# A change to a kernel

A Trainium2 kernel in raw Bass. Each change is traced through the code before it is run; then its result is given, and at the end why.

## The inputs

From the reference program:

~~~python
D_MODEL = 1024
BATCH = 1
SEQ = 1024
DEPTH = 1
DEC_BATCH = 8
DEC_SEQ = 4
PAST_LEN = 8192
PAGE_SIZE = 128
HEAD_DIM = 64
N_HEADS = 8
D_ATTN = N_HEADS * HEAD_DIM
D_CONV = D_MODEL - D_ATTN
CONV_WIDTH = 3
WINDOWS = (128, 512, 2048)
DILATIONS = (1, 4, 16)
MAX_WINDOW = max(WINDOWS)
Q_BLOCK = 128
D_IN = 3 * D_ATTN + 3 * D_CONV
D_FF = -(-8 * D_MODEL // (3 * 256)) * 256
RMS_EPS = 1e-6
ATTN_SCALE = HEAD_DIM ** -0.5
NEG_INF = -1e30
kernel_name = "hymba_longnet_shortconv_step"
_drawn_inputs = setup_inputs
def setup_inputs(seed: int = 0) -> dict:
    key = jax.random.key(seed)
    ks = jax.random.split(key, 16)
    f32 = jnp.float32
    n_buf = min(MAX_WINDOW, PAST_LEN)
    def nrm(k, shape, scale):
        return jax.random.normal(k, shape, f32) * scale
    return {
        'x_prompt': nrm(ks[0], (BATCH, SEQ, D_MODEL), 1.0),
        'x_sample': nrm(ks[1], (DEC_BATCH, DEC_SEQ, D_MODEL), 1.0),
        'state_attn_k': nrm(ks[2], (DEPTH, DEC_BATCH, n_buf, N_HEADS, HEAD_DIM), 1.0),
        'state_attn_v': nrm(ks[3], (DEPTH, DEC_BATCH, n_buf, N_HEADS, HEAD_DIM), 1.0),
        'state_conv': nrm(ks[4], (DEPTH, DEC_BATCH, CONV_WIDTH - 1, D_CONV), 1.0),
        'norm_mix_g': 1.0 + nrm(ks[5], (DEPTH, D_MODEL), 0.01),
        'w_in': nrm(ks[6], (DEPTH, D_MODEL, D_IN), D_MODEL ** -0.5),
        'w_conv': nrm(ks[7], (DEPTH, CONV_WIDTH, D_CONV), CONV_WIDTH ** -0.5),
        'w_out': nrm(ks[8], (DEPTH, D_ATTN + D_CONV, D_MODEL), (D_ATTN + D_CONV) ** -0.5),
        'norm_ffn_g': 1.0 + nrm(ks[9], (DEPTH, D_MODEL), 0.01),
        'w_gate': nrm(ks[10], (DEPTH, D_MODEL, D_FF), D_MODEL ** -0.5),
        'w_up': nrm(ks[11], (DEPTH, D_MODEL, D_FF), D_MODEL ** -0.5),
        'w_down': nrm(ks[12], (DEPTH, D_FF, D_MODEL), D_FF ** -0.5),
        'norm_final_g': 1.0 + nrm(ks[13], (D_MODEL,), 0.01),
    }
def setup_inputs(seed=0):
    import zlib
    import numpy as np
    out = dict(_drawn_inputs(seed))
    spreads = {}
    factors = {'norm_mix_g': 3.827,
     'norm_ffn_g': 39.864,
     'norm_final_g': 30.028,
     'state_attn_k': 2.942,
     'state_attn_v': 3.572}
    for name, (base, spread) in spreads.items():
        noise = np.random.default_rng([zlib.crc32(name.encode()), seed]).standard_normal(out[name].shape)
        drawn = base * np.exp(spread * noise) if base else spread * noise
        out[name] = __import__('jax').numpy.asarray(drawn.astype(out[name].dtype))
    for name, factor in factors.items():
        out[name] = (out[name] * factor).astype(out[name].dtype)
    return out
~~~

## The kernel

This version passes the check below. Parts that the changes do not touch are left out, as marked.

~~~python
from contextlib import ExitStack
import numpy as np
import concourse.bass as bass
from concourse import mybir
F32 = mybir.dt.float32
F32R = mybir.dt.float32r
I32 = mybir.dt.int32
I16 = mybir.dt.int16
ALU = mybir.AluOpType
ACT = mybir.ActivationFunctionType
AX = mybir.AxisListType
P = 128
D = 1024
KT = D // P
PROMPT = 1024
NB, NT = 8, 4
SAMP = NB * NT
TOK = PROMPT + SAMP
NC = 3
CH = TOK // NC
HEADS, HD = 8, 64
DA = HEADS * HD
PAST = 2048
FF = 2816
GROUPS = FF // (2 * P)
EPS = 1e-6
LN2, LN3 = float(np.log(2.0)), float(np.log(3.0))
MASKED = -1e30
SLOPE = [2.0 ** -(h + 1) for h in range(HEADS)]
FAR = 1536
KEYS = 4 * FAR // 16 + PAST - FAR
KBLK = KEYS // P
ROW = KEYS + SAMP
HALF = ROW // 2
QK_UNITS, V_UNITS, CONV_UNITS, OUT_UNITS, FFN_UNITS = 8, 4, 12, 8, 6 * GROUPS
UNITS = QK_UNITS + V_UNITS + CONV_UNITS + OUT_UNITS + FFN_UNITS
# ... lines 37 to 39 left out
RING = 3
STAGE = 2
PROWS = 4
QK_JOBS = QK_UNITS * NC
VT = PROMPT // P + 1
V_JOBS = 2 * VT
CONV_JOBS = CONV_UNITS * NC
IN_JOBS = QK_JOBS + V_JOBS + CONV_JOBS
def f32(ap):
    return ap.bitcast(F32)
def build(nc, xT, w, gains, taps, conv_state, state_k, state_v, yT, kT, v_out, conv_tail):
    with ExitStack() as ctx:
        def sb(name, shape, dt=F32):
            return ctx.enter_context(nc.sbuf_tensor(name, shape, dt))
        def sem(name):
            return ctx.enter_context(nc.semaphore(name))
# ... lines 56 to 62 left out
        with nc.sbuf_tensor("v_buf", [P, 2, 2048], F32) as v_buf:
# ... lines 64 to 92 left out
        with nc.sbuf_tensor("resid", [P, KT * TOK], F32) as resid:
# ... lines 94 to 126 left out
        ps = ctx.enter_context(nc.psum_tensor("ps", [P, 8, 512], F32))
        qk_d = nc.dram_tensor("qk_d", [8, P, 2, TOK], F32).ap()
        v_d = nc.dram_tensor("v_d", [HEADS, P, KT, P], F32).ap()
# ... lines 130 to 165 left out
        def norm_slot(which, i):
            return sq6[i % 6] if which == 0 else out32[:, 2 + i % 2, :]
        def cols(c):
            return slice(CH * c, CH * (c + 1))
        @block.sync
        def _(sp):
            def unit(u, slot=None):
                if slot is not None or u >= STAGE:
                    sp.wait_ge(w_split, 2 * (u - STAGE) + 2)
                s = u % STAGE if slot is None else slot
                sp.dma_start(w_stage[:, s, :], w[u]).then_inc(w_in[s], 16)
# ... lines 177 to 184 left out
            def load_keys(m):
                b, hp = divmod(m, 4)
                if m >= 2:
                    sp.wait_ge(s_scored, m - 1)
                sp.dma_start(k_ring[m % 2][:, :, SAMP * (1 - b):SAMP * (1 - b) + KEYS],
                             state_k[hp, :, 4 * b:4 * b + 4, :]).then_inc(k_ld[m % 2], 16)
            def load_values(n):
                b, i = divmod(n, KBLK)
                if n >= 2:
                    sp.wait_ge(s_pv, n - 1)
                sp.dma_start(v_ring[n % 2], state_v[i, :, 4 * b:4 * b + 4, :]).then_inc(v_ld[n % 2], 16)
            for u in range(QK_UNITS):
# ... lines 197 to 205 left out
                if u in FIRST_KEYS_BEHIND:
                    sp.wait_ge(y_done, NC * KT)
                    load_keys(FIRST_KEYS_BEHIND.index(u))
            for i in range(V_JOBS):
                j, vb, tt = QK_JOBS + i, i // VT, i % VT
# ... lines 211 to 222 left out
                if i in SCORES_BEHIND:
                    load_keys(SCORES_BEHIND.index(i) + 2)
            unit(15)
            sp.wait_ge(job_done, QK_JOBS + V_JOBS)
# ... lines 227 to 251 left out
            def load_head(hh, tile):
                r = slice(HD * hh, HD * hh + HD)
                s = st_in[hh]
                for half in range(2):
                    d = slice(HD * half, HD * half + HD)
                    sp.dma_start(f32(st_q[hh][d]), qk_d[tile, r, half, 0:PROMPT]).then_inc(s, 16)
                    sp.dma_start(f32(st_khi[hh][d]), qk_d[4 + tile, r, 0, 0:PROMPT]).then_inc(s, 16)
                    sp.dma_start(f32(st_klo[hh][d]), qk_d[4 + tile, r, 1, 0:PROMPT]).then_inc(s, 16)
                sp.dma_start(f32(st_v[hh]), v_d[2 * tile + hh]).then_inc(s, 16)
# ... lines 261 to 291 left out
        def _(pool):
# ... lines 293 to 297 left out
            def split(u, slot, stage, arrived, released, hi=None, lo=None):
                pool.wait_ge(w_in[stage], arrived)
                if released is not None:
                    pool.wait_ge(job_done, released)
                    pool.tensor_tensor(gate_cell[:, 0:1], ones[:, 0:1], ones[:, 0:1], ALU.mult)
                hi, lo = (w_hi[:, slot, :], w_lo[:, slot, :]) if hi is None else (hi, lo)
                pool.tensor_copy(hi, w_stage[:, stage, :]).then_inc(w_split, 1)
                pool.wait_ge(w_split, 2 * u + 1)
                pool.tensor_tensor(lo, w_stage[:, stage, :], f32(hi), ALU.subtract).then_inc(w_split, 1)
            def straight(u):
                if u in (CONV0 - 1, FFN0 + 3, UNITS - 1):
                    split(u, None, u % STAGE, 16 * (u // STAGE + 1), None, last_hi, last_lo)
                    return
                before = FFN0 if u == FFN0 + 6 else u - RING
                split(u, u % RING, u % STAGE, 16 * (u // STAGE + 1), jobs_through(before) if u >= RING else None)
# ... lines 313 to 328 left out
            def conv_low(p):
                pool.wait_ge(conv_hi, p + 1)
                pool.tensor_tensor(pair_lo[:, p, :], acc_c, f32(pair_hi[:, p, :]), ALU.subtract).then_inc(conv_lo, 1)
            for u in range(3, OUT0 + 1):
                straight(u)
                if u >= CONV0 + 5 and (u - CONV0 - 5) % 3 == 0:
                    conv_low((u - CONV0 - 5) // 3)
            conv_low(3)
            def normalise(it, s):
                it, back, s = lagged(it, s)
                n = P * (s % KT + 1)
                if s % KT >= POOL_TILE:
                    pool.wait_ge(rec_done, 16 * it + s + 1 - 16 * back)
                    pool.tensor_tensor(prow[s % PROWS][:, 0:n], prow[s % PROWS][:, 0:n],
                                       row_rec[:, s % 4:s % 4 + 1].broadcast_to([P, n]),
                                       ALU.mult).then_inc(pool_normed, 1)
            def tick(it, s, first=False, last=False):
                if in_range(s - 1, first, last):
                    normalise(it, s - 1)
# ... lines 348 to 353 left out
            def hidden_low(it, u):
                g, half = lows_behind(u)
                if g is None:
                    return
                for i in range(NC * half, NC * half + NC):
                    f, c = divmod(i, NC)
                    pool.wait_ge(hid_hi, 12 * it + 6 * g + i + 1)
                    pool.tensor_tensor(pair_lo[:, 2 * (g % 2) + f, cols(c)], silu[:, f, cols(c)],
                                       f32(pair_hi[:, 2 * (g % 2) + f, cols(c)]), ALU.subtract).then_inc(hid_lo, 1)
# ... lines 363 to 383 left out
        def _(pe):
            def unit_ready(u):
                pe.wait_ge(w_split, 2 * u + 2)
            def three_pass(out, unit_slot, k, wcols, rhs_hi, rhs_lo, first, last):
                w = (last_hi, last_lo) if unit_slot is None else (w_hi[:, unit_slot], w_lo[:, unit_slot])
                hi, lo = w[0][:, wcols], w[1][:, wcols]
                pe.matmul(out, hi, rhs_hi, start=first, stop=False)
                pe.matmul(out, hi, rhs_lo, start=False, stop=False)
                return pe.matmul(out, lo, rhs_hi, start=False, stop=last)
            def tile_job(bank, c, slot):
                for k in range(KT):
                    mm = three_pass(ps[:, bank, 0:CH], slot, k, slice(P * k, P * k + P),
                                    act_hi[:, k, cols(c)], act_lo[:, k, cols(c)], k == 0, k == KT - 1)
                mm.then_inc(job_done, 1)
# ... lines 398 to 412 left out
            def sample_scores(m):
                b, hp = divmod(m, 4)
                pe.wait_ge(q_kept, 8)
                pe.wait_ge(own_put, m + 1)
                pe.wait_ge(k_ld[m % 2], 16 * (m // 2 + 1))
                if m == 4:
                    pe.wait_ge(s_copied, 3)
                for half in range(2):
                    for j in range(4):
                        mm = pe.matmul(ps[32 * j:32 * j + 32, 6 + half, 0:HALF], q_blk[:, hp, 4 * b + j, :],
                                       k_ring[m % 2][:, j, HALF * half:HALF * half + HALF], start=(hp == 0), stop=(hp == 3))
                mm.then_inc(s_scored, 1)
            def sample_turn(b):
                first, own = SAMP * (1 - b), KEYS * b
                pe.wait_ge(s_exped, b + 1)
                for i in range(KBLK):
                    mm = pe.transpose(ps[:, 6 + i // 4, P * (i % 4):P * (i % 4) + P],
                                      s_row[:, first + P * i:first + P * i + P], ident[:, :])
                pe.transpose(ps[0:SAMP, 7, 384:512], s_row[:, own:own + SAMP], ident[:, :]).then_inc(s_turned, 1)
            def sample_own_values(b):
                pe.wait_ge(s_copied, 3 * b + 3)
                if b:
                    pe.wait_ge(s_kept, 1)
                for j in range(4):
                    pe.matmul(ps[32 * j:32 * j + 32, 5, :], s_turn[0:SAMP, 7, 32 * j:32 * j + 32], v_s[:, :],
                              start=True, stop=False)
            def sample_values(n):
                b, i = divmod(n, KBLK)
                pe.wait_ge(v_ld[n % 2], 16 * (n // 2 + 1))
                for j in range(4):
                    mm = pe.matmul(ps[32 * j:32 * j + 32, 5, :], s_turn[:, i, 32 * j:32 * j + 32], v_ring[n % 2][:, j, :],
                                   start=False, stop=(i == KBLK - 1))
                mm.then_inc(s_pv, 1)
            def sample_channels(b):
                pe.wait_ge(s_weighed, b + 1)
                for n in range(4):
                    mm = pe.matmul(ps[:, 5, 16 * n:16 * n + 16], o_b[:, P * n:P * n + P], sel_t[:, :],
                                   start=True, stop=True)
                mm.then_inc(s_chan, 1)
            for i in range(V_JOBS):
# ... lines 453 to 467 left out
                if i in SCORES_BEHIND:
                    sample_scores(SCORES_BEHIND.index(i))
            def conv_bank_free(cj):
                if cj < 0:
                    pe.wait_ge(job_copied, QK_JOBS + 12 + conv_bank(cj) + 1)
                    return
                p, r = divmod(cj, 9)
                pe.wait_ge((h_copied, c_used, b_used)[r // NC], NC * p + r % NC + 1)
            for cj in range(CONV_JOBS):
# ... lines 477 to 486 left out
                if cj in VALUES_BEHIND:
                    sample_values(VALUES_BEHIND.index(cj))
                for m in range(4):
                    if cj == LATE_SCORES_BEHIND[m]:
# ... lines 491 to 497 left out
                if cj in LATE_VALUES_BEHIND:
                    sample_values(KBLK + LATE_VALUES_BEHIND.index(cj))
                if cj == 31:
                    sample_channels(1)
# ... lines 502 to 504 left out
            def scores(it, s):
                it, back, s = lagged(it, s)
                hh, i = divmod(s, KT)
                if i == 0:
                    pe.wait_ge(st_in[hh], 112 * it + 112 * (1 - back))
                if not (is_first(it, back) and s < 2):
                    pe.wait_ge(biased, 16 * it + s - 1 - 16 * back)
                q = st_q[hh][:, P * i:P * i + P]
# ... lines 513 to 518 left out
            def turn(it, s):
                it, back, s = lagged(it, s)
                if is_first(it, back) and s == 0:
                    pe.wait_ge(b_used, 12)
                    pe.wait_ge(s_kept, 2)
                done, per = (pool_normed, 2 * (KT - POOL_TILE)) if s % KT >= POOL_TILE else (normed, 2 * POOL_TILE)
                pe.wait_ge(done, per * it + norstd_through(s) - per * back)
                for f, (fs, bank, k0, nk) in enumerate(FILLS):
                    if fs != s:
                        continue
                    if not (is_first(it, back) and f < 3):
                        pe.wait_ge(pt_lo_done, 24 * it + f - 2 - 24 * back)
                    for k in range(nk):
# ... lines 532 to 534 left out
            def values(it, s):
# ... lines 536 to 538 left out
                pe.wait_ge(pt_lo_done, 24 * it + fills_through(s) - 24 * back)
                if not (is_first(it, back) and u == 0):
                    pe.wait_ge(o_sum, 8 * it + u - 8 * back)
                for k in range(i + 1):
# ... lines 543 to 547 left out
            def tick(it, s, first=False, last=False):
                if (s - VALUES_LAG) % 2 == 1 and in_range(s - VALUES_LAG, first, last):
                    values(it, s - VALUES_LAG)
                if in_range(s - TURN_LAG, first, last):
                    turn(it, s - TURN_LAG)
                if not last:
                    scores(it, s)
            for s in range(16):
                tick(0, s, first=True)
            for it in range(1, 4):
                for s in range(16):
                    tick(it, s)
            for s in range(LAST_TICKS):
                tick(4, s, last=True)
            pe.wait_ge(o_sum, 32)
            pe.wait_ge(mix_lo, 4 * HEADS)
            pe.wait_ge(s_mixed, 2)
            pe.wait_ge(conv_lo, 4)
            def sum_of_squares(which, c):
                pe.wait_ge((h_ss, last_ss)[which], chunk_end(which, c))
                if which == 0 and c == 2:
                    pe.wait_ge(mean_sq, NC + 1)
                bank = 6 + c % 2 if which == 0 else c
                pe.matmul(ps[:, bank, 0:CH], ones[:, :], ssum[:, cols(c)], start=True, stop=True).then_inc(ss_all, 1)
            for j, (n, c) in enumerate(OUT_ORDER):
                unit_ready(OUT0 + n)
                if j >= 6:
                    pe.wait_ge(h_done, j - 5)
                for k in range(KT):
                    hi, lo = (act_hi, act_lo) if k < 4 else (pair_hi, pair_lo)
                    mm = three_pass(ps[:, j % 6, 0:CH], (OUT0 + n) % RING, k, slice(P * k, P * k + P),
                                    hi[:, k % 4, cols(c)], lo[:, k % 4, cols(c)], k == 0, k == KT - 1)
                mm.then_inc(job_done, 1)
                if j in SUMS_BEHIND:
                    sum_of_squares(0, SUMS_BEHIND.index(j))
            def gate_up(it, g, first=False):
                if first:
                    for i, (n, c) in enumerate(FIRST_JOBS):
                        if n == 0:
                            pe.wait_ge(lo_done, LOWS + KT * (c + 1))
                        if n >= 2:
                            pe.wait_ge(silu_done, FIRST_GATES.index((n - 2, c)) + 1)
                        unit_ready(FFN0 + n)
                        tile_job(3 * (n % 2) + c, c, None if n == 3 else (FFN0 + n) % RING)
                        if i == 0:
                            sum_of_squares(0, 2)
                    return
                for n in range(4):
                    u = FFN0 + 6 * g - 2 + n
                    unit_ready(12 * it + u)
                    for c in range(NC):
                        if n >= 2:
                            pe.wait_ge(silu_done, 12 * it + 6 * g + 3 * (n - 2) + c + 1)
                        elif it == 0 and g == 1:
                            pe.wait_ge(hidden, FIRST_GATES.index((n, c)) + 1)
                        else:
                            pe.wait_ge(hidden, 12 * it + 6 * (g - 1) + 3 * n + c + 1)
                        tile_job(3 * (n % 2) + c, c, u % RING)
            def down(it, g, last=False):
                u0 = UNITS - 2 if last else FFN0 + 6 * (g + 1) + 2
                unit_ready(u0 + 1 if last else 12 * it + u0 + 1)
                pe.wait_ge(hid_lo, 12 * it + 6 * g + 6)
                if last:
                    pe.wait_ge(added, NC * KT * (GROUPS - 1))
                else:
                    pe.wait_ge(hidden, 12 * it + 6 * (g + 1) + 1)
                for i in range(NC * KT):
                    n, c = LAST_ORDER[i] if last else divmod(i, NC)
                    if i >= 2:
                        if last:
                            pe.wait_ge(h_done, NC * KT + i - 1)
                        else:
                            pe.wait_ge(added, 48 * it + 24 * g + i - 1)
                    for f in range(2):
                        hi, lo = (last_hi, last_lo) if last and f else (w_hi[:, (u0 + f) % RING], w_lo[:, (u0 + f) % RING])
                        hi, lo = hi[:, P * n:P * n + P], lo[:, P * n:P * n + P]
                        out = ps[:, 6 + i % 2, 0:CH]
                        x_hi, x_lo = (t[:, 2 * (g % 2) + f, cols(c)] for t in (pair_hi, pair_lo))
                        pe.matmul(out, hi, x_hi, start=(f == 0), stop=False)
                        pe.matmul(out, hi, x_lo, start=False, stop=False)
                        mm = pe.matmul(out, lo, x_hi, start=False, stop=(f == 1))
                    mm.then_inc(job_done, 1)
                    if last and i in LAST_SUMS_BEHIND:
                        sum_of_squares(1, LAST_SUMS_BEHIND.index(i))
                if last:
                    sum_of_squares(1, 2)
            gate_up(0, 0, first=True)
            for it in range(5):
                for g in (1, 2):
                    gate_up(it, g)
                    down(it, g - 1)
            down(5, 0, last=True)
        @block.scalar
        def _(act):
            def copy(out, in_):
                return act.activation(out, in_, ACT.Copy)
            def take_root(which, c):
                act.wait_ge(mean_sq, NC * which + c + 1)
                act.activation(rstd[:, cols(c)], rstd[:, cols(c)], ACT.Sqrt).then_inc(root, 1)
            def normal_hi(which, c):
                for k in range(KT):
                    i = KT * c + k
                    if which == 1 and c == NC - 1:
                        for _ in range(SILU_BEHIND.get(k, 0)):
                            next(first_silus)
                    act.wait_ge(y_done, NC * KT * which + i + 1)
                    copy(act_hi[:, k, cols(c)], norm_slot(which, i)).then_inc(hi_done, 1)
            for k in range(KT):
                act.wait_ge(x_in[k], 16)
                if k >= 2:
                    act.wait_ge(ss_done, k - 1)
                act.activation(sq[k % 2], res[:, k, :], ACT.Square).then_inc(sq_done, 1)
            for c in range(NC):
                take_root(0, c)
            for c in range(NC):
                normal_hi(0, c)
            for j in range(QK_JOBS + V_JOBS):
                act.wait_ge(job_done, j + 1)
                if j >= 2:
                    act.wait_ge(part_lo, j - 1)
                if rows_before(j):
                    act.wait_ge(rows_stored[j % 2], 16 * rows_before(j))
                if j < QK_JOBS:
                    copy(out32[:, j % 2, :], ps[:, j % 6, 0:CH]).then_inc(job_copied, 1)
                else:
                    i = j - QK_JOBS
                    m = P if i % VT < VT - 1 else SAMP
                    copy(out32[0:m, j % 2, 0:256], ps[0:m, i % 6, 0:256]).then_inc(job_copied, 1)
            def sample_exp(b):
                act.wait_ge(s_biased, b + 1)
                act.activation(s_row, s_row, ACT.Exp, scale=-1.0, bias=s_neg[:, b:b + 1],
                               accum_out=s_sum[:, b:b + 1]).then_inc(s_exped, 1)
            def sample_turned(b):
                act.wait_ge(s_turned, b + 1)
                if b:
                    act.wait_ge(s_pv, KBLK)
                else:
                    for c in range(2):
                        act.wait_ge(part_stored[c], 16 * PARTS_STORED[c])
                copy(s_turn[:, 0:4, :], ps[:, 6, :].rearrange("p (i r) -> p i r", i=4)).then_inc(s_copied, 1)
                copy(s_turn[:, 4:7, :], ps[:, 7, 0:384].rearrange("p (i r) -> p i r", i=3)).then_inc(s_copied, 1)
                copy(s_turn[0:SAMP, 7, :], ps[0:SAMP, 7, 384:512]).then_inc(s_copied, 1)
            def conv_gates(p):
                if p:
                    act.wait_ge(c_used, NC * p)
                else:
                    act.wait_ge(tables_done, 1)
                for c in range(NC):
                    cj = 9 * p + c
                    act.wait_ge(job_done, QK_JOBS + V_JOBS + cj + 1)
                    copy(h_c[:, cols(c)], ps[:, conv_bank(cj), 0:CH]).then_inc(h_copied, 1)
            def conv_high(p):
                act.wait_ge(b_used, NC * p + NC)
                copy(pair_hi[:, p, :], acc_c).then_inc(conv_hi, 1)
            sample_exp(0)
            conv_gates(0)
            sample_turned(0)
            conv_high(0)
            conv_gates(1)
            sample_exp(1)
            sample_turned(1)
            conv_high(1)
            conv_gates(2)
            conv_high(2)
            conv_gates(3)
            conv_high(3)
            def exponentials(it, s):
                act.wait_ge(biased, 16 * it + s + 1)
                n = P * (s % KT + 1)
                act.activation(prow[s % PROWS][:, 0:n], prow[s % PROWS][:, 0:n], ACT.Exp, scale=-1.0,
                               bias=row_neg[:, s % 4:s % 4 + 1],
                               accum_out=row_sum[:, s % 4:s % 4 + 1]).then_inc(exped, 1)
            def high(it, s):
                it, back, s = lagged(it, s)
                u = s // 2
                for f, (fs, bank, k0, nk) in enumerate(FILLS):
                    if fs != s:
                        continue
                    act.wait_ge(turned, 24 * it + f + 1 - 24 * back)
                    if not (is_first(it, back) and u < 2):
                        act.wait_ge(pv_done, 8 * it + u - 1 - 8 * back)
                    copy(pts_hi[u % 2][:, k0:k0 + nk, P * (s % 2):P * (s % 2) + P],
                         ps[:, bank, 0:P * nk].rearrange("p (k t) -> p k t", k=nk)).then_inc(pt_hi_done, 1)
            def lower_half(it, s):
                it, back, s = lagged(it, s)
                u = s // 2
                act.wait_ge(pv_done, 8 * it + u + 1 - 8 * back)
                if not (is_first(it, back) and u < 2):
                    act.wait_ge(o_sum, 8 * it + u - 1 - 8 * back)
                copy(o_low[u % 2], ps[HD:P, 7, 0:256]).then_inc(low_done, 1)
            def outputs(it, s):
                it, back, s = lagged(it, s)
                u = s // 2
                r = slice(HD * (u // 4), HD * (u // 4) + HD)
                act.wait_ge(o_sum, 8 * it + u + 1 - 8 * back)
                copy(act_hi[r, it - back, 256 * (u % 4):256 * (u % 4) + 256], o32[u % 2][r]).then_inc(mix_hi, 1)
            def tick(it, s, first=False, last=False):
                if not last:
                    exponentials(it, s)
                if (s - HALF_LAG) % 2 == 1 and in_range(s - HALF_LAG, first, last):
                    lower_half(it, s - HALF_LAG)
                if in_range(s - HIGH_LAG, first, last):
                    high(it, s - HIGH_LAG)
                if (s - MIX_LAG) % 2 == 1 and in_range(s - MIX_LAG, first, last):
                    outputs(it, s - MIX_LAG)
            for s in range(16):
                tick(0, s, first=True)
            with act.Fori(1, 4) as it:
                for s in range(16):
                    tick(it, s)
            for s in range(LAST_TICKS):
                tick(4, s, last=True)
            def square(which, j):
                n, c = H_ORDERS[which][j]
                act.wait_ge(h_done, NC * KT * which + j + 1)
                if j >= 6:
                    act.wait_ge((h_ss, last_ss)[which], j - 5)
                act.activation(sq6[j % 6], res[:, n, cols(c)], ACT.Square).then_inc(h_sq, 1)
            def first_silu():
                for i, (f, c) in enumerate(FIRST_GATES):
                    act.wait_ge(job_done, OUT_JOB0 + 24 + FIRST_JOBS.index((f, c)) + 1)
                    yield act.activation(silu[:, f, cols(c)], ps[:, 3 * f + c, 0:CH], ACT.Silu).then_inc(silu_done, 1)
            first_silus = first_silu()
            for j in range(NC * KT):
                square(0, j)
                if j in SUMS_BEHIND:
                    take_root(1, SUMS_BEHIND.index(j))
                    normal_hi(1, SUMS_BEHIND.index(j))
            take_root(1, 2)
            normal_hi(1, 2)
            def gates(it, g, first=False):
                job = 72 * it + FFN_JOB0 + 36 * g
                if first:
                    for _ in first_silus:
                        pass
                for i in range(0 if first else 6):
                    f, c = divmod(i, NC)
                    act.wait_ge(job_done, job + i + 1)
                    act.wait_ge(hid_lo, 12 * it + 6 * (g - 1) + i + 1)
                    act.activation(silu[:, f, cols(c)], ps[:, 3 * f + c, 0:CH], ACT.Silu).then_inc(silu_done, 1)
                for i in range(6):
                    f, c = divmod(i, NC)
                    act.wait_ge(hidden, FIRST_GATES.index((f, c)) + 1 if first else 12 * it + 6 * g + i + 1)
                    if not first:
                        act.wait_ge(job_done, job)
                    copy(pair_hi[:, 2 * (g % 2) + f, cols(c)], silu[:, f, cols(c)]).then_inc(hid_hi, 1)
            gates(0, 0, first=True)
            with act.Fori(0, 5) as it:
                for g in (1, 2):
                    gates(it, g)
            for j in range(NC * KT):
                square(1, j)
                if j - 1 in LAST_SUMS_BEHIND:
                    take_root(2, LAST_SUMS_BEHIND.index(j - 1))
            take_root(2, 2)
        @block.vector
        def _(dve):
            chain = Chain(dve, dve_chain)
            def count_steps(out, age, age_n, n_i, a, b, scale):
                yield chain(dve.tensor_scalar(n_i, age_n, 3, None, ALU.bitwise_and))
                yield chain(dve.tensor_scalar(b, n_i, 0.0, None, ALU.is_equal))
                yield chain(dve.scalar_tensor_tensor(a, age, 512.0, b, ALU.is_le, ALU.mult))
                yield chain(dve.scalar_tensor_tensor(a, age, 128.0, a, ALU.is_le, ALU.add))
                yield chain(dve.tensor_scalar(n_i, age_n, 15, None, ALU.bitwise_and))
                yield chain(dve.tensor_scalar(b, n_i, 0.0, None, ALU.is_equal))
                yield chain(dve.scalar_tensor_tensor(b, age, 2048.0, b, ALU.is_le, ALU.mult))
                yield chain(dve.tensor_tensor(a, a, b, ALU.add))
                yield chain(dve.scalar_tensor_tensor(a, age, 0.0, a, ALU.is_ge, ALU.mult))
                yield chain(dve.tensor_scalar(b, a, 0.0, MASKED * scale, ALU.is_equal, ALU.mult))
                yield chain(dve.tensor_scalar(out, a, 2.0, LN2 * scale, ALU.is_equal, ALU.mult))
                yield chain(dve.tensor_tensor(out, out, b, ALU.add))
                yield chain(dve.tensor_scalar(b, a, 3.0, LN3 * scale, ALU.is_equal, ALU.mult))
                yield chain(dve.tensor_tensor(out, out, b, ALU.add))
            def row_constants():
                chain(dve.tensor_scalar(row_i[:, 1:2], row_i[:, 0:1], 3, None, ALU.arith_shift_right))
                chain(dve.tensor_scalar(row_i[:, 2:3], row_i[:, 1:2], 3, None, ALU.bitwise_and))
                chain(dve.tensor_scalar(row_i[:, 3:4], row_i[:, 0:1], 7, None, ALU.bitwise_and))
                chain(dve.tensor_copy(row_f[:, 1:4], row_i[:, 1:4]))
                chain(dve.tensor_scalar(slope_i[:, :], row_f[:, 3:4], -2.0 ** 23, 129 * 2.0 ** 23, ALU.mult, ALU.add))
                chain(dve.tensor_scalar(slope_n[:, :], slope_i[:, :].bitcast(F32), -1.0, None, ALU.mult))
                chain(dve.tensor_scalar(head_mask[:, :, :], head_i, row_f[:, 3:4], None, ALU.is_equal))
                chain(dve.tensor_scalar(sel_t[:, :], col_i[:, :], row_f[:, 1:2], None, ALU.is_equal))
            def key_steps():
                token, turn = row_f[:, 1:2], row_f[:, 2:3]
                own = key_age.rearrange("p (n k) -> p n k", k=SAMP)[:, 0:30:29, :]
                ok = key_a.rearrange("p (n k) -> p n k", k=SAMP)[:, 0:30:29, :]
                yield chain(dve.tensor_scalar(key_age[:, SAMP:SAMP + KEYS], key_i[:, :], turn, None, ALU.add))
                yield chain(dve.tensor_scalar(own, own_i[:, :, :], token, None, ALU.add))
                yield chain(dve.tensor_scalar(ok, own, turn, None, ALU.is_le))
                yield chain(dve.scalar_tensor_tensor(own, own, 1.0, ok, ALU.add, ALU.mult))
                yield chain(dve.tensor_scalar(own, own, 1.0, None, ALU.subtract))
                yield chain(dve.tensor_copy(key_t, key_age))
                yield from count_steps(key_bias, key_age, key_t, key_n, key_a, key_b, 8.0)
                yield chain(dve.scalar_tensor_tensor(key_bias, key_age, slope_n[:, 0:1], key_bias, ALU.mult, ALU.add))
            def table_steps():
                yield from key_steps()
                yield from count_steps(count8, age_i[:, :], age_i[:, :], work[:, 2048:2560].bitcast(I16),
                                       work[:, 0:1024], work[:, 1024:2048], 8.0)
            def mean_square(which, c):
                if which == 0:
                    dve.wait_ge(ss_done, KT)
                else:
                    dve.wait_ge(ss_all, NC * (which - 1) + c + 1)
                bank = 6 + c % 2 if which == 1 else c
                dve.tensor_scalar(rstd[:, cols(c)], ps[:, bank, 0:CH], 1.0 / D, EPS, ALU.mult, ALU.add).then_inc(mean_sq, 1)
            def normal(which, c, k, dst):
                if k == 0:
                    dve.wait_ge(root, NC * which + c + 1)
                    chain(dve.reciprocal(rstd[:, cols(c)], rstd[:, cols(c)]))
                dve.scalar_tensor_tensor(dst, res[:, k, cols(c)], g_sb[:, which, k:k + 1], rstd[:, cols(c)],
                                         ALU.mult, ALU.mult).then_inc(y_done, 1)
            def norm(which, c):
                def low(i):
                    k = i % KT
                    if which == 0 and k % 2:
                        return
                    dve.wait_ge(hi_done, NC * KT * which + i + 1)
                    dve.tensor_tensor(act_lo[:, k, cols(c)], norm_slot(which, i), f32(act_hi[:, k, cols(c)]),
                                      ALU.subtract).then_inc(lo_done, 1)
                for k in range(KT):
                    i = KT * c + k
                    if which == 0 and i >= 6:
                        dve.wait_ge((lo_done, pool_lo)[k % 2], i // 2 - 2)
                    elif which and i >= 2:
                        dve.wait_ge(lo_done, LOWS + i - 1)
                    normal(which, c, k, norm_slot(which, i))
                    if k >= 1:
                        low(i - 1)
                low(KT * c + KT - 1)
# ... lines 877 to 879 left out
            for c in range(NC):
                norm(0, c)
            dve.memset(neg8slope[:, :], -8.0 * SLOPE[0])
            dve.wait_ge(made, 2)
# ... lines 884 to 886 left out
            def low_part(j, hi, lo, src, wait):
                dve.wait_ge(part_hi, wait)
                dve.tensor_tensor(lo, src, f32(hi), ALU.subtract).then_inc(part_lo, 1)
            def put_own(m):
                b, hp = divmod(m, 4)
                if m >= 2:
                    dve.wait_ge(s_scored, m - 1)
                dve.tensor_copy(k_ring[m % 2][:, :, KEYS * b:KEYS * b + SAMP],
                                k_s[:, hp, :].unsqueeze(1).broadcast_to([P, 4, SAMP])).then_inc(own_put, 1)
            his = 0
            for j in range(QK_JOBS + V_JOBS):
                dve.wait_ge(job_copied, j + 1)
                src, hl = out32[:, j % 2, :], out_hl[:, j % 2, :]
                if j < QK_JOBS:
                    n, c = QK_ORDER[j]
                    if c == NC - 1 and n < 4:
                        if n == 0:
                            dve.wait_ge(q_zeroed, 1)
# ... lines 905 to 911 left out
                else:
# ... lines 913 to 915 left out
                    hi, lo = parts[:, :, 0, :], parts[:, :, 1, :]
                if j >= QK_JOBS and tt == VT - 1:
                    dve.tensor_copy(v_s[:, 256 * vb:256 * vb + 256],
                                    out32[0:SAMP, j % 2, 0:256]).then_inc(part_lo, 1)
                else:
# ... lines 921 to 924 left out
                    low_part(j, hi, lo, src, his)
                next(tables, None)
                if j == QK_JOBS - 1:
                    dve.wait_ge(k_kept, 4)
                    put_own(0)
                    put_own(1)
                if j - QK_JOBS in SCORES_BEHIND:
                    put_own(SCORES_BEHIND.index(j - QK_JOBS) + 2)
            for _ in tables:
                pass
            dve.memset(u_c[:, 0:2], 0.0).then_inc(tables_done, 1)
            def sample_biased(b):
                dve.wait_ge(s_scored, 4 * b + 4)
                if b == 0:
                    for c in range(2):
                        dve.wait_ge(rows_stored[c], 16 * ROWS_STORED[c])
                else:
                    dve.wait_ge(s_turned, b)
                dve.tensor_tensor_reduce(
                    s_row.rearrange("p (a n) -> p a n", a=2), ps[:, 6:8, 0:HALF],
                    key_bias[:, SAMP * b:SAMP * b + ROW].rearrange("p (a n) -> p a n", a=2), -HD ** -0.5, 3e38,
                    ALU.add, ALU.min, s_neg[:, b:b + 1]).then_inc(s_biased, 1)
            def sample_weighed(b):
                dve.wait_ge(s_pv, KBLK * (b + 1))
                dve.wait_ge(s_scored, 8)
                chain(dve.reciprocal(s_rec[:, b:b + 1], s_sum[:, b:b + 1]))
                dve.scalar_tensor_tensor(o_b, ps[:, 5, :], s_rec[:, b:b + 1],
                                         head_mask[:, :, :].rearrange("p h d -> p (h d)"), ALU.mult,
                                         ALU.mult).then_inc(s_weighed, 1)
            def sample_kept(b):
                dve.wait_ge(s_chan, b + 1)
                dve.tensor_copy(o_s[:, :, 16 * b:16 * b + 16],
                                ps[:, 5, 0:64].rearrange("p (n t) -> p n t", n=4)).then_inc(s_kept, 1)
# ... lines 958 to 988 left out
            def conv_out(p):
                for c in range(NC):
                    cj = 9 * p + 2 * NC + c
                    dve.wait_ge(job_done, QK_JOBS + V_JOBS + cj + 1)
                    dve.tensor_tensor(acc_c[:, cols(c)], ps[:, conv_bank(cj), 0:CH], acc_c[:, cols(c)],
                                      ALU.mult).then_inc(b_used, 1)
            def head_bias(hh):
                chain(dve.scalar_tensor_tensor(bias_h[hh], age_i[:, :], neg8slope[:, 0:1], count8, ALU.mult, ALU.add))
                chain(dve.tensor_scalar(neg8slope[:, :], neg8slope[:, :], 0.5, None, ALU.mult))
# ... lines 998 to 1024 left out
            def reciprocals(it, s):
                it, back, s = lagged(it, s)
                dve.wait_ge(exped, 16 * it + s + 1 - 16 * back)
                dve.reciprocal(row_rec[:, s % 4:s % 4 + 1], row_sum[:, s % 4:s % 4 + 1]).then_inc(rec_done, 1)
            def biased_scores(it, s):
                hh, i = divmod(s, KT)
                n = P * (i + 1)
                dve.tensor_tensor_reduce(
                    prow[s % PROWS][:, 0:n],
                    ps[:, 2 * (s % 2):2 * (s % 2) + 2, :].rearrange("p a b -> p (a b)")[:, 0:n],
                    bias_h[hh][:, 896 - P * i:1024], -HD ** -0.5, 3e38, ALU.add, ALU.min,
                    row_neg[:, s % 4:s % 4 + 1]).then_inc(biased, 1)
            def normalise(it, s):
                it, back, s = lagged(it, s)
                n = P * (s % KT + 1)
                if s % KT >= POOL_TILE:
                    return
                dve.wait_ge(rec_done, 16 * it + s + 1 - 16 * back)
                dve.tensor_scalar(prow[s % PROWS][:, 0:n], prow[s % PROWS][:, 0:n], row_rec[:, s % 4:s % 4 + 1], None,
                                  ALU.mult).then_inc(normed, 1)
            def low_probs(it, s):
                it, back, s = lagged(it, s)
                u = s // 2
                for f, (fs, bank, k0, nk) in enumerate(FILLS):
                    if fs != s:
                        continue
                    dve.wait_ge(pt_hi_done, 24 * it + f + 1 - 24 * back)
                    qs = slice(P * (s % 2), P * (s % 2) + P)
                    dve.tensor_tensor(pts_lo[u % 2][:, k0:k0 + nk, qs],
                                      ps[:, bank, 0:P * nk].rearrange("p (k t) -> p k t", k=nk),
                                      f32(pts_hi[u % 2][:, k0:k0 + nk, qs]), ALU.subtract).then_inc(pt_lo_done, 1)
            def outputs(it, s):
                it, back, s = lagged(it, s)
                u = s // 2
                r = slice(HD * (u // 4), HD * (u // 4) + HD)
                if not (is_first(it, back) and u < 2):
                    dve.wait_ge(mix_lo, 8 * it + u - 1 - 8 * back)
                dve.wait_ge(low_done, 8 * it + u + 1 - 8 * back)
                dve.tensor_tensor(o32[u % 2][r], ps[0:HD, 7, 0:256], o_low[u % 2], ALU.add).then_inc(o_sum, 1)
            def mixed(it, s):
                it, back, s = lagged(it, s)
                u = s // 2
                r = slice(HD * (u // 4), HD * (u // 4) + HD)
                qs = slice(256 * (u % 4), 256 * (u % 4) + 256)
                dve.wait_ge(mix_hi, 8 * it + u + 1 - 8 * back)
                dve.tensor_tensor(act_lo[r, it - back, qs], o32[u % 2][r], f32(act_hi[r, it - back, qs]),
                                  ALU.subtract).then_inc(mix_lo, 1)
            def tick(it, s, first=False, last=False):
                if not last:
                    if s % KT == BIAS_TICK:
                        head_bias((s // KT + 1) % 2)
                    dve.wait_ge(scored, 16 * it + s + 1)
                    if not (first and s < PROWS):
                        back = 1 if s < PROWS else 0
                        dve.wait_ge(turned, 24 * it + fills_through((s - PROWS) % 16) - 24 * back)
                if in_range(s - 1, first, last):
                    reciprocals(it, s - 1)
                if not last:
                    biased_scores(it, s)
                if (s - SUM_LAG) % 2 == 1 and in_range(s - SUM_LAG, first, last):
                    outputs(it, s - SUM_LAG)
                if in_range(s - 1, first, last):
                    normalise(it, s - 1)
                if in_range(s - LOW_LAG, first, last):
                    low_probs(it, s - LOW_LAG)
                if (s - MIX_LOW_LAG) % 2 == 1 and in_range(s - MIX_LOW_LAG, first, last):
                    mixed(it, s - MIX_LOW_LAG)
            for s in range(16):
                tick(0, s, first=True)
            with dve.Fori(1, 4) as it:
                start = chain.loop(it - 1, HEAD_CHAIN, 3)
                for s in range(16):
                    tick(it, s)
                chain.end(start)
            for s in range(LAST_TICKS):
                tick(4, s, last=True)
            def add_product(which, j):
                n, c = H_ORDERS[which][j]
                dve.wait_ge(job_done, (OUT_JOB0, LAST_JOB0)[which] + j + 1)
                if which == 0:
                    dve.wait_ge(x2_in[n], 16)
                bank = j % 6 if which == 0 else 6 + j % 2
                dve.tensor_tensor(res[:, n, cols(c)], ps[:, bank, 0:CH], res[:, n, cols(c)],
                                  ALU.add).then_inc(h_done, 1)
            def add_squares(j):
                n, c = OUT_ORDER[j]
                dve.wait_ge(h_sq, j + 1)
                if n == 0:
                    dve.tensor_copy(ssum[:, cols(c)], sq6[j % 6]).then_inc(h_ss, 1)
                else:
                    dve.wait_ge(h_ss, OUT_ORDER.index((n - 1, c)) + 1)
                    dve.tensor_tensor(ssum[:, cols(c)], ssum[:, cols(c)], sq6[j % 6], ALU.add).then_inc(h_ss, 1)
            for j in range(NC * KT):
                add_product(0, j)
                if j >= 1:
                    add_squares(j - 1)
                if j in SUMS_BEHIND:
                    mean_square(1, SUMS_BEHIND.index(j))
                    norm(1, SUMS_BEHIND.index(j))
            add_squares(NC * KT - 1)
            mean_square(1, 2)
            norm(1, 2)
            def hidden_of(it, g, first=False):
                for i in range(6):
                    f, c = FIRST_GATES[i] if first else divmod(i, NC)
                    job = OUT_JOB0 + 24 + FIRST_JOBS.index((2 + f, c)) if first else 72 * it + FFN_JOB0 + 36 * g + 6 + i
                    dve.wait_ge(job_done, job + 1)
                    dve.wait_ge(silu_done, 12 * it + 6 * g + i + 1)
                    dve.tensor_tensor(silu[:, f, cols(c)], ps[:, 3 * f + c, 0:CH], silu[:, f, cols(c)],
                                      ALU.mult).then_inc(hidden, 1)
            hidden_of(0, 0, first=True)
            with dve.Fori(0, 5) as it:
                for g in (1, 2):
                    hidden_of(it, g)
                    for i in range(NC * KT):
                        n, c = divmod(i, NC)
                        dve.wait_ge(job_done, 72 * it + FFN_JOB0 + 36 * g + 12 + i + 1)
                        dve.tensor_tensor(res[:, n, cols(c)], ps[:, 6 + i % 2, 0:CH], res[:, n, cols(c)],
                                          ALU.add).then_inc(added, 1)
            tiles = []
            for j in range(NC * KT):
                add_product(1, j)
                if tiles:
                    normal(2, *tiles.pop(0))
                if j - 1 in LAST_SUMS_BEHIND:
                    c = LAST_SUMS_BEHIND.index(j - 1)
                    mean_square(2, c)
                    tiles += [(c, k, res[:, k, cols(c)]) for k in range(KT)]
            for tile in tiles:
                normal(2, *tile)
            mean_square(2, 2)
            for k in range(KT):
                normal(2, 2, k, res[:, k, cols(2)])
class Chain:
    def __init__(self, eng, sem):
        self.eng, self.sem, self.base, self.n = eng, sem, 0, 0
    def __call__(self, ins):
        ins.then_inc(self.sem, 1)
        self.n += 1
        self.eng.wait_ge(self.sem, self.base + self.n)
    def loop(self, it, per, turns):
        self.base, self.per, self.turns = it * per, per, turns
        return self.n
    def end(self, start):
        assert self.n - start == self.per, (self.n - start, self.per)
        self.base, self.n = 0, start + self.per * self.turns
QK_ORDER = [(n, c) for c in range(NC) for n in (0, 1)] + [(n, c) for n in range(2, QK_UNITS) for c in range(NC)]
OUT_ORDER = [(n, c) for n in range(OUT_UNITS - 3) for c in range(NC)] + [
    (n, c) for c in range(NC) for n in range(OUT_UNITS - 3, OUT_UNITS)]
LAST_ORDER = [(n, c) for c in range(NC) for n in range(KT)]
FIRST_GATES = [(f, c) for c in range(NC) for f in range(2)]
FIRST_JOBS = [(2 * kind + f, c) for cs in ((0, 1), (2,)) for kind in range(2) for c in cs for f in range(2)]
SILU_BEHIND = {0: 2, 2: 1, 5: 1}
H_ORDERS = [OUT_ORDER, LAST_ORDER]
CONV_RING = 5
FIRST_KEYS_BEHIND = [1, 2]
SCORES_BEHIND = [1, 2, 9, 14]
LATE_SCORES_BEHIND = [4, 4, 9, 12]
VALUES_BEHIND = [3, 5, 7, 9, 10, 11, 13]
LATE_VALUES_BEHIND = [19, 20, 21, 22, 23, 25, 26]
HEAD_CHAIN = 2 * 2
TURN_LAG, VALUES_LAG = 3, 5
HIGH_LAG, HALF_LAG, MIX_LAG = 1, 3, 4
LOW_LAG, SUM_LAG, MIX_LOW_LAG = 2, 4, 6
LAST_TICKS = MIX_LOW_LAG + 1
BIAS_TICK = 1
POOL_TILE = 2
OUT_JOB0 = IN_JOBS
FFN_JOB0 = OUT_JOB0 + 24 + 12 - 36
LAST_JOB0 = OUT_JOB0 + 24 + 12 + 36 * (GROUPS - 1)
LOWS = NC * KT // 2
SUMS_BEHIND = [18, 22]
LAST_SUMS_BEHIND = [11, 19]
def chunk_end(which, c):
    return max(j for j, (n, cc) in enumerate(H_ORDERS[which]) if cc == c) + 1
def jobs_through(u):
    if u < QK_UNITS:
        return QK_ORDER.index((u, NC - 1)) + 1
    if u < CONV0:
        return QK_JOBS + VT * ((u - QK_UNITS) // 2 + 1)
    if u < OUT0:
        return QK_JOBS + V_JOBS + NC * (u - CONV0 + 1)
    if u < FFN0:
        return IN_JOBS + OUT_ORDER.index((u - OUT0, NC - 1)) + 1
    if u < FFN0 + 4:
        return IN_JOBS + len(OUT_ORDER) + FIRST_JOBS.index((u - FFN0, NC - 1)) + 1
    g, s = divmod(u - FFN0 - 4, 6)
    base = OUT_JOB0 + 24 + 12 + 36 * g
    return base + (NC * (s + 1) if s < 4 else 36)
def lows_behind(u):
    if u in (FFN0 + 5, FFN0 + 6):
        return 0, u - FFN0 - 5
    g, s = divmod(u - FFN0 - 3, 6)
    return (g, s) if g >= 1 and s < 2 else (None, None)
def conv_bank(cj):
    return (cj + 4) % CONV_RING
def parts_before(j):
    return sum(1 for i in range(j % 2, j, 2) if not (i >= QK_JOBS and (i - QK_JOBS) % VT == VT - 1))
def rows_before(j):
    return sum(1 for i in range(j % 2, j, 2) if i >= QK_JOBS // 2)
PARTS_STORED = [parts_before(QK_JOBS + V_JOBS), parts_before(QK_JOBS + V_JOBS + 1)]
ROWS_STORED = [rows_before(QK_JOBS + V_JOBS), rows_before(QK_JOBS + V_JOBS + 1)]
def fills():
    out = []
    for s in range(2 * KT):
        i = s % KT
        if i < 4:
            out.append((s, 0, i + 1))
        else:
            out += [(s, 0, 4), (s, 4, i - 3)]
    return [(s, 4 + f % 3, k0, n) for f, (s, k0, n) in enumerate(out)]
FILLS = fills()
def lagged(it, s):
    return it, (1 if s < 0 else 0), s % 16
def is_first(it, back):
    return isinstance(it, int) and it - back == 0
def in_range(s, first, last):
    return s >= 0 if first else s < 0 if last else True
def norstd_through(s):
    return sum(1 for i in range(s + 1) if (i % KT >= POOL_TILE) == (s % KT >= POOL_TILE))
def fills_through(s):
    return sum(1 for f in FILLS if f[0] <= s)
def score_blocks(i):
    n = P * (i + 1)
    return [(0, max(256, n))] if n <= 512 else [(0, 512), (1, max(256, n - 512))]
def weight_units(w_in, w_out, w_gate, w_up, w_down):
    def tile(w, c):
        return w[:, c:c + P].reshape(KT, P, P).transpose(1, 0, 2).reshape(P, 1024)
    def wide(w, c, half):
        return w[512 * half:512 * half + 512, c:c + 256].reshape(4, P, 256).transpose(1, 0, 2).reshape(P, 1024)
    def gates(g):
        return [tile(w_gate, 256 * g), tile(w_gate, 256 * g + P), tile(w_up, 256 * g), tile(w_up, 256 * g + P)]
    def downs(g):
        return [w_down[256 * g + P * f:256 * g + P * f + P, :] for f in range(2)]
    units = [tile(w_in, P * n) for n in range(8)]
    units += [wide(w_in, 2 * DA + 256 * vb, half) for vb in range(2) for half in range(2)]
    for p in range(4):
        units += [tile(w_in, 3 * DA + off + P * p) for off in (0, 2 * (D - DA), D - DA)]
    units += [tile(w_out, P * n) for n in range(KT)]
    units += gates(0)
    for g in range(1, GROUPS):
        units += gates(g) + downs(g - 1)
    units += downs(GROUPS - 1)
    return np.ascontiguousarray(np.stack(units))
def in_reach(state):
    rows = np.asarray(state)[0].reshape(NB, PAST, DA)
    far = rows[:, :FAR].reshape(NB, FAR // 16, 16, DA)[:, :, :NT].reshape(NB, FAR // 16 * NT, DA)
    return np.concatenate([far, rows[:, FAR:]], axis=1)
def kernel(x_prompt, x_sample, state_attn_k, state_attn_v, state_conv, norm_mix_g, w_in, w_conv, w_out,
# ... lines 1274 to 1291 left out
    args = [nc.dram_tensor(f"in_{n}", v.shape, F32, kind="ExternalInput").ap() for n, v in arrays.items()]
    args += [nc.dram_tensor(f"out_{n}", s, F32, kind="ExternalOutput").ap() for n, s in outs.items()]
# ... lines 1294 to 1305 left out
~~~

## The check

Each version is built for the chip and then run in the instruction-level simulator with its race detector on. The run must end, and the outputs must be finite and agree with the reference within bounds. A version can fail by a data race, a semaphore race, a deadlock, NaN or inf, wrong values, a read of memory that it has not written, or a refusal by the build. The simulator fills memory that was never written with NaN and refuses most reads of bytes that still belong to an earlier tile. The race detector takes semaphore waits and drains, with what follows from them, as order. Queue order serves between TensorE's matmuls and transposes, except in the row-tile case below; on another engine it does not order a compute instruction's write after an earlier compute instruction's read, whatever the distance. It also counts as data races, when nothing orders them, two engines on one PSUM bank and 32-partition quadrant, reads included; two matmuls from different row tiles of one tiling mode into one bank and quadrant; and two Pool instructions in which different Q7 cores both read or both write the same 16 partitions, the cores being counted from each operand's start partition. A wait on an engine's compute instruction covers its earlier compute instructions. Most reads of SBUF or PSUM bytes last written under another tensor's name are refused, padding included.

## Change 1, to the kernel above

~~~diff
--- before.py
+++ after.py
@@ -644,12 +644,9 @@
             def take_root(which, c):
                 act.wait_ge(mean_sq, NC * which + c + 1)
                 act.activation(rstd[:, cols(c)], rstd[:, cols(c)], ACT.Sqrt).then_inc(root, 1)
-            def normal_hi(which, c):
-                for k in range(KT):
+            def normal_hi(which, c, ks=range(KT)):
+                for k in ks:
                     i = KT * c + k
-                    if which == 1 and c == NC - 1:
-                        for _ in range(SILU_BEHIND.get(k, 0)):
-                            next(first_silus)
                     act.wait_ge(y_done, NC * KT * which + i + 1)
                     copy(act_hi[:, k, cols(c)], norm_slot(which, i)).then_inc(hi_done, 1)
             for k in range(KT):
@@ -772,9 +769,17 @@
                 square(0, j)
                 if j in SUMS_BEHIND:
                     take_root(1, SUMS_BEHIND.index(j))
-                    normal_hi(1, SUMS_BEHIND.index(j))
+                if j == SUMS_BEHIND[0]:
+                    normal_hi(1, 0)
+            normal_hi(1, 1, range(0, 4))
+            next(first_silus)
+            next(first_silus)
+            normal_hi(1, 1, range(4, 8))
             take_root(1, 2)
-            normal_hi(1, 2)
+            normal_hi(1, 2, range(0, 5))
+            next(first_silus)
+            next(first_silus)
+            normal_hi(1, 2, range(5, 8))
             def gates(it, g, first=False):
                 job = 72 * it + FFN_JOB0 + 36 * g
                 if first:
@@ -1120,8 +1125,10 @@
                     add_squares(j - 1)
                 if j in SUMS_BEHIND:
                     mean_square(1, SUMS_BEHIND.index(j))
-                    norm(1, SUMS_BEHIND.index(j))
+                if j == SUMS_BEHIND[0]:
+                    norm(1, 0)
             add_squares(NC * KT - 1)
+            norm(1, 1)
             mean_square(1, 2)
             norm(1, 2)
             def hidden_of(it, g, first=False):
@@ -1173,8 +1180,7 @@
     (n, c) for c in range(NC) for n in range(OUT_UNITS - 3, OUT_UNITS)]
 LAST_ORDER = [(n, c) for c in range(NC) for n in range(KT)]
 FIRST_GATES = [(f, c) for c in range(NC) for f in range(2)]
-FIRST_JOBS = [(2 * kind + f, c) for cs in ((0, 1), (2,)) for kind in range(2) for c in cs for f in range(2)]
-SILU_BEHIND = {0: 2, 2: 1, 5: 1}
+FIRST_JOBS = [(n, c) for c in range(NC) for n in range(4)]
 H_ORDERS = [OUT_ORDER, LAST_ORDER]
 CONV_RING = 5
 FIRST_KEYS_BEHIND = [1, 2]
~~~

### Trace

1. Hunks in order.
 - `normal_hi` gets `ks=range(KT)` and loses the embedded `next(first_silus)`. It touches act_hi, norm_slot (out32 slots 2 and 3), y_done and hi_done.
 - In the scalar loop, `take_root(1, 1)` stays behind j=22. `normal_hi(1, 1)` moves after the loop and is split 4/4 around two silus. `normal_hi(1, 2)` is split 5/3 around two more, and the last two stay in `gates(0, 0, first=True)`. It touches silu, banks 0, 3, 1, 4 and silu_done.
 - In the vector loop, `mean_square(1, 1)` stays behind j=22, while `norm(1, 1)` moves after `add_squares(23)`.
 - `FIRST_JOBS` becomes chunk-major: (0,0),(1,0),(2,0),(3,0),(0,1),…,(3,2). `SILU_BEHIND` is deleted. It touches the job indices used by PE, ACT, DVE and `jobs_through`.

2. Names and counts. `SILU_BEHIND` had its only printed reader in the removed block. `first_silus = first_silu()` stands before the j loop, so every `next` comes after it. Four `next` calls plus the drain in `gates` give six, the length of FIRST_GATES. The ks ranges cover 0..7 once per chunk, so hi_done still ends at 48 in i order. FIRST_JOBS still has 12 distinct entries, so OUT_JOB0+24+12 keeps its meaning.

3. The vector loop around j=22. OUT_ORDER places chunk 0's last tiles at j=15..17, chunk 1's at 18..20 and chunk 2's at 21..23, so chunk_end is 18, 21, 24. At j=22 PE issues `sum_of_squares(0, 1)`, which waits h_ss 21; DVE supplied that through `add_squares(20)` in turn 21. DVE's `mean_square(1, 1)` waits ss_all 2, reads bank 7 and raises mean_sq to 5. ACT's `take_root(1, 1)` waits mean_sq 5 and raises root to 5. ACT then reaches `square(0, 23)`, which needs h_done 24 from DVE turn 23. DVE turn 23 needs h_sq 23 from ACT's earlier square. `add_squares(23)` needs h_sq 24. Nothing here waits for norm(1, 1), so this part advances.

4. Is rstd or res stale for the delayed norm(1, 1)? `normal` at k=0 waits `root` NC+1+1 = 5, matching take_root(1, 1). That wait follows mean_sq 5, a DVE instruction later than the chunk 1 add_products (j at most 20), so the res read is ordered. The reciprocal is chained. `mean_square(1, 2)` writes other columns and still comes before take_root(1, 2), which expects mean_sq 6.

5. The out32 slots in norm(1, 1). i=8 waits lo_done 12+7, i=9 waits 12+8, and i=15 waits 12+14. Each is the low of i-2, which itself waited on hi_done 24+i-1, so both readers of slot 2+i%2 are finished.

6. Does ACT's early silu close a cycle? After hi for i=8..11, ACT waits for PE jobs (0,0) and (1,0), indices 0 and 1.
 - Job 0 waits lo_done 12+8, complete at the end of norm(1, 0).
 - `sum_of_squares(0, 2)` then waits h_ss 24, from add_squares(23), issued before norm(1, 1), and mean_sq 4, already passed.
 - Job 1 has no further lo wait. Its units are FFN0 and FFN0+1; their Pool splits wait for jobs of units three back, all OUT jobs.
 
 Neither job needs hi 12..15, on which DVE is stuck meanwhile. ACT therefore gets silus 0 and 1 and goes on to k=4..7.

7. Middle trips on PE.
 - Job 2 is (2,0): silu_done FIRST_GATES.index((0,0))+1 = 1, bank 0.
 - Job 3 is (3,0): silu_done 2, bank 3.
 - Job 4 is (0,1): lo_done 12+16, bank 1. DVE reaches it once ACT copies k=4..7.
 - Job 5 is (1,1), bank 4.
 
 DVE then takes mean_square(1, 2) on ss_all 3, issued behind job 0. ACT takes the root and copies i=16..20, then waits jobs 4 and 5. These need no hi of chunk 2. It follows with k=5..7.
 - Job 6, (2,1), waits silu_done index((0,1))+1 = 3.
 - Job 7, (3,1), waits silu_done 4.

8. Last trips. Job 8 is (0,2): lo_done 12+24, bank 2; all 24 lows are issued by DVE before `hidden_of`. Job 9 is (1,2). ACT drains silus 5 and 6 in `gates`. Jobs 10 and 11 wait silu_done 5 and 6. DVE's `hidden_of` waits job indices 2, 3, 6, 7, 10, 11 with silu_done 1..6, both increasing. The pair_hi copies wait hidden at 1, 3, 5, 2, 4, 6, all reached. No hidden increment is needed inside the first twelve jobs, so DVE being late with hidden_of blocks nothing.

9. PSUM reuse. Could job 0 overwrite bank 0 before OUT job 18 is added? lo_done 20 comes after add_product(0, 18) in DVE order. Could job 1 overwrite bank 3 while DVE reads OUT job 21? PE has first passed h_ss 24, a DVE increment after all 24 add_products. That same wait covers banks 1, 4, 2 and 5. Up jobs on 0/3, 1/4, 2/5 each wait for the silu that read the gate. The next writes, gate_up(0, 1), wait hidden index((n,c))+1 for the same bank 3*(n%2)+c. Bank 6 is written by the third sum after mean_sq 4 (its previous read); down(0, 0) reaches banks 6 and 7 after hidden 7, later than every mean_square(1, ·).

10. Weight slots. `jobs_through` now yields FFN0+1 → index 9+1 = 10, FFN0+2 → 11, FFN0 → 9, relative to job 24 of OUT. Unit FFN0+4 overwrites FFN0+1's slot after job (1,2); FFN0+5 after (2,2); FFN0+6 takes FFN0's slot after (0,2). Each is the last use of its unit. FFN0+3 lives in last_hi, so PE needs only units already split when it asks for n=3 at job 3, earlier than before. Pool issues FFN0+3 before FFN0+4's wait at 10 jobs, so no circular wait. `hidden_low(0, FFN0+5)` waits hid_hi 3, which follows job 10 and needs no later unit.

11. Overwrites of act_hi and act_lo. Chunk 1 columns were read by OUT jobs up to 20. The write follows y_done, root 5, mean_sq 5 and ss_all 2, a PE instruction after those jobs. Chunk 2 columns follow ss_all 3 in the same way, after OUT job 23.

12. The silu write now precedes take_root(1, 2). Its allocation lies in left-out lines, so an overlap with another buffer cannot be excluded from print alone. For sq6, the likeliest neighbour, the last DVE read is add_squares(23), before y_done 24+9, which ACT has passed. For ssum, the third sum might still be reading when silu 0 is written, but nothing printed links the two. The silu reads themselves are ordered: hidden_of waits silu_done, and the copy waits hidden.

13. Weighing up. No wait cycle, stale read or bank conflict appears in the printed lines. The riskiest access is job (1,0) into bank 3 and its early silu, closed by `pe.wait_ge((h_ss, last_ss)[which], chunk_end(which, c))` at 24. The residue is silu's unseen placement. The forecast is a pass.

Verdict before the run: it passes the check (chance of passing: 90 in 100).

### Result

The version passed the check. It also gave the right result on a Trainium2 chip.

## Why change 1 passed

A near version deadlocked:

~~~text
DeadlockException: Deadlock detected!
simulate(): machine quiescent with 27 timeline(s) still parked — deadlock:
  core 0 I-11278: parked on SemWait { wait: SyncWait { sync_type: semaphore, id: 164, ant_name: Some("mean_sq"), wait_mode: sem_ge_imm, wait_value: Some(6), wait_reg: None }, receive_overhead_ns: 8 }
  core 0 I-12874: parked on SemWait { wait: SyncWait { sync_type: semaphore, id: 150, ant_name: Some("hi_done"), wait_mode: sem_ge_imm, wait_value: Some(37), wait_reg: None }, receive_overhead_ns: 7 }
[cut]
~~~

From that version to this one:

~~~diff
--- before.py
+++ after.py
@@ -775,6 +775,6 @@
             next(first_silus)
             next(first_silus)
+            normal_hi(1, 1, range(4, 8))
             take_root(1, 2)
-            normal_hi(1, 1, range(4, 8))
             normal_hi(1, 2, range(0, 5))
             next(first_silus)
~~~

The fragile place is ACT's order of `normal_hi(1, 1, range(4, 8))` and `take_root(1, 2)`. DVE now issues `norm(1, 1)` before `mean_square(1, 2)`, and `low` inside it waits `hi_done` at NC*KT + i + 1. Only ACT's copies raise that semaphore.

In this version ACT makes the copies for i=12..15 first. DVE can then finish chunk 1, meet ss_all 3 and raise mean_sq to 6, which `take_root(1, 2)` awaits.

In the near version the two lines stand the other way round. The message shows a wait on `mean_sq` 6, which is `take_root(1, 2)` (3 + 2 + 1), and a wait on `hi_done` 37, which is `low(12)` (24 + 12 + 1). Copy 12 sits behind the root on ACT, and `mean_square(1, 2)` sits behind `low(12)` on DVE: a cycle. The message names no engines; of the printed waits, the values fit those two only.

The kernel before the change was protected because `normal_hi(1, 1)` ran whole inside the j loop.

The early silus close no cycle either: of the lows, jobs 0 and 1 need only chunk 0's, `lo_done` at 20, and the sum between them needs `h_ss` 24, which DVE raises before `norm(1, 1)`.

The deciding rule comes from the code: each engine meets its waits in program order, so a wait must not precede the work that its own increment depends on. The message confirms it.

The trace in hindsight. The forecast was right. Steps 6 and 7 decided it: step 6 sees that DVE is stuck on hi 12..15 while ACT takes the first two silus, and step 7 releases it with k=4..7 before `mean_square(1, 2)` and the root. That is the order the near version breaks, though the trace did not single it out; its riskiest pick was job (1,0) into bank 3. Step 12 left open whether silu overlaps ssum or another buffer, since the allocations are left out; the pass reports no such race, and the chip run gave the right result.

To carry over. When a normalisation is moved behind another loop and its copies are split around new waits, list both engines' orders: every copy awaited by subtractions that the other engine issues ahead of its next statistic must come before the wait on that statistic.
